# A change to a kernel

A Trainium2 kernel in raw Bass for eight cores. Each change is traced through the code before it is run; then its result is given, and at the end why.

## The inputs

From the reference program:

~~~python
D_MODEL = 1024
BATCH = 1
SEQ = 4096
DEPTH = 1
GRID_W = 64
CTX_LEN = 256
D_MIX = D_MODEL
D_A = D_MIX // 2
D_B = D_MIX - D_A
CHUNK = 128
SGU_GROUPS = 4
SGU_CH = D_A // SGU_GROUPS
NA_HEAD_DIM = 64
NA_HEADS = D_B // NA_HEAD_DIM
WIN_R = 8
WIN_C = 16
D_IN = 3 * D_A + 4 * D_B
BRANCH_WIDTHS = (D_A, D_A, D_A, D_B, D_B, D_B, D_B)
SPLIT_POINTS = tuple(int(s) for s in np.cumsum(BRANCH_WIDTHS)[:-1])
KV_START = 3 * D_A + D_B
KV_END = 3 * D_A + 3 * D_B
EPS = 1e-6
NEG_INF = -1e30
kernel_name = "hybrid_sgu_natten_prefix_block"
_drawn_inputs = setup_inputs
def setup_inputs(seed: int = 0) -> dict:
    key = jax.random.key(seed)
    ks = jax.random.split(key, 16)
    f32 = jnp.float32
    nrm = lambda k, shape: jax.random.normal(k, shape, dtype=f32)
    return {
        "x": nrm(ks[0], (BATCH, SEQ, D_MODEL)),
        "c": nrm(ks[1], (BATCH, D_MODEL)),
        "ctx": nrm(ks[2], (BATCH, CTX_LEN, D_MODEL)),
        "c_ctx": nrm(ks[3], (D_MODEL,)),
        "w_ada": nrm(ks[4], (DEPTH, D_MODEL, 3 * D_MODEL)) * (0.5 * D_MODEL ** -0.5),
        "b_ada": nrm(ks[5], (DEPTH, 3 * D_MODEL)) * 0.02,
        "norm_g": 1.0 + 0.02 * nrm(ks[6], (DEPTH, D_MODEL)),
        "w_in": nrm(ks[7], (DEPTH, D_MODEL, D_IN)) * D_MODEL ** -0.5,
        "sgu_norm_g": 1.0 + 0.02 * nrm(ks[8], (DEPTH, D_A)),
        "w_spatial": nrm(ks[9], (DEPTH, SGU_GROUPS, CHUNK, CHUNK)) * CHUNK ** -0.5,
        "b_spatial": nrm(ks[10], (DEPTH, SGU_GROUPS, CHUNK)) * 0.02,
        "q_norm_g": 1.0 + 0.02 * nrm(ks[11], (DEPTH, NA_HEAD_DIM)),
        "k_norm_g": 1.0 + 0.02 * nrm(ks[12], (DEPTH, NA_HEAD_DIM)),
        "rpb": nrm(ks[13], (DEPTH, NA_HEADS, 2 * WIN_R - 1, 2 * WIN_C - 1)) * 0.02,
        "w_out": nrm(ks[14], (DEPTH, D_MIX, D_MODEL)) * D_MIX ** -0.5,
    }
def setup_inputs(seed=0):
    import zlib
    import numpy as np
    out = dict(_drawn_inputs(seed))
    spreads = {}
    factors = {'ctx': 5.773,
     'b_ada': 6.379,
     'norm_g': 8.0,
     'sgu_norm_g': 8.0,
     'b_spatial': 8.0,
     'q_norm_g': 8.0,
     'k_norm_g': 8.0,
     'rpb': 8.0}
    for name, (base, spread) in spreads.items():
        noise = np.random.default_rng([zlib.crc32(name.encode()), seed]).standard_normal(out[name].shape)
        drawn = base * np.exp(spread * noise) if base else spread * noise
        out[name] = __import__('jax').numpy.asarray(drawn.astype(out[name].dtype))
    for name, factor in factors.items():
        out[name] = (out[name] * factor).astype(out[name].dtype)
    return out
~~~

## The kernel

This version passes the check below. Parts that the changes do not touch are left out, as marked.

~~~python
from contextlib import ExitStack
import numpy as np
import concourse.bass as bass
from concourse import mybir
F32 = mybir.dt.float32
F32R = mybir.dt.float32r
ACT = mybir.ActivationFunctionType
ALU = mybir.AluOpType
AX = mybir.AxisListType
CORES = 8
P = 128
D = 1024
KT = D // P
SEQ, CTX = 4096, 256
DA = 512
# ... lines 16 to 25 left out
TILES = LT + CTX // P
# ... lines 27 to 41 left out
FIRST = OT
# ... lines 43 to 45 left out
LATE_WEIGHTS = 7
BRING = 4
PAIRS = 8 // 2
PRING = 4
SRING, AHEAD = 3, 3
V_STORES = 4
NKV, NIN, NW = 2 * KT, 7 * KT, 9 * KT
# ... lines 53 to 58 stand in the diff
FIRST_K, FIRST_V = (7, 5, 0, 1), (6, 2, 3)
COL_BANKS, TOK_BANKS = (0, 1, 2, 3), (4, 5, 6, 7)
B_SCORE = (2, 0)
B_PT, B_O = 4, (6, 7)
B_OUT = ((2, 3), (0, 1), (4, 5), (6, 7))
HALF = KT // 2
STEPS = [[(k, c) for c in range(4)] for k in range(HALF)] + [[(k, c) for k in range(HALF, KT)] for c in range(4)]
# ... lines 66 to 76 left out
def build_program(nc):
# ... lines 78 to 85 left out
    w_d = inp("weights", [NW, P, DA])
# ... lines 87 to 95 left out
    def sb(name, shape, dt=F32, stack=es):
        return stack.enter_context(nc.sbuf_tensor(name, shape, dt))
    def overlay(name, *stages):
        made, most = [], 0
        for stage in stages:
            with ExitStack() as here:
                made.append([sb(n, s, dt, here) for n, s, dt in stage])
            most = max(most, sum(int(np.prod(s[1:])) for _, s, _ in stage))
        sb(name, [P, most])
        return made
    def sem(name):
        return es.enter_context(nc.semaphore(name))
    ident = sb("ident", [P, P])
# ... lines 109 to 115 left out
    x_sumsq, x_meansq, x_rstd = (sb(n, [P, TILES]) for n in ("x_sumsq", "x_meansq", "x_rstd"))
    h_sumsq, h_meansq, h_rstd = (sb(n, [P, 2, H]) for n in ("h_sumsq", "h_meansq", "h_rstd"))
    v_sumsq, v_meansq, v_rstd = (sb(n, [P, OT, GROUPS]) for n in ("v_sumsq", "v_meansq", "v_rstd"))
    least, den, rden_col = sb("least", [P, SRING]), sb("den", [P, 2, H]), sb("rden_col", [P, H])
    bias, mask = [sb(f"bias{i}", [P, KEYS]) for i in range(BRING)], [sb(f"mask{i}", [P, LAT]) for i in range(2)]
    w_a = sb("w_a", [P, KT, 2, DA], F32R)
    raw = [sb(f"w_raw{i}", [P, DA]) for i in range(RAW)]
# ... lines 123 to 129 stand in the diff
    (w_b,), (q,), out_bufs = overlay(
        "at_queries", [("w_b", [P, KT, 2, DA], F32R)], [("q", [P, 2, H, NG, P], F32R)],
        [(f"x_res{i}", [P, D], F32) for i in range(OT)] + [(f"result{i}", [P, DA], F32) for i in range(4)])
    x_res, result = out_bufs[:OT], out_bufs[OT:]
    x_t, (sg_T,) = overlay("at_silu", [(f"x_t{i}", [P, D], F32) for i in range(2)],
                           [("silu_gT", [P, GROUPS, OWN], F32)])
    (cond_st, *mod_part), (qkn0, qkn1, _, squares), at_scores = overlay(
# ... lines 137 to 140 left out
    (normed_first, _, x_third, _, normed_second, _, x_fourth), streaming, spreading, gating, attending = overlay(
# ... lines 142 to 165 left out
    banks = es.enter_context(nc.psum_tensor("banks", [P, 8, DA], F32))
    bank_pairs = banks[:].rearrange("p b c -> p (b c)")
# ... lines 168 to 175 left out
    vwin_in = [[sem(f"v_win_in{i}_{j}") for j in range(LC)] for i in range(2)]
    bias_in = [sem(f"bias_in{i}") for i in range(BRING)]
    mask_in = [sem(f"mask_in{i}") for i in range(2)]
    xres_in, y_out = sem("x_res_in"), [sem(f"y_out{i}") for i in range(4)]
    ident_cleared, ident_ready, half_ready = sem("ident_cleared"), sem("ident_ready"), sem("half_ready")
    consts_ready, cond_tanhed, cond_cleared, cond_made, picked, pick_made = (
        sem(n) for n in ("consts_ready", "cond_tanhed", "cond_cleared", "cond_made", "picked", "pick_made"))
    mods_summed, mods_taken, mods_turned, cols_made = (
# ... lines 184 to 190 stand in the diff
    k_done, v_done, q_done = sem("k_done"), sem("v_done"), sem("q_done")
    squared, summed, meaned, rooted, qk_normed = (sem("qk_squared"), sem("qk_summed"), sem("qk_meaned"),
                                                  sem("qk_rooted"), sem("qk_normed"))
    turned, turned_hi, turned_split = sem("qk_turned"), sem("qk_turned_hi"), sem("qk_turned_split")
    v_copied, q_copied = sem("v_copied"), sem("q_copied")
    gb_done, gb_tanhed, gb_silued = sem("gb_done"), sem("gb_tanhed"), sem("gb_silued")
    va_done, va_gelued, va_squared, va_meaned, va_rooted, va_normed = (
# ... lines 198 to 204 left out
        sem(n) for n in ("gate_tanhed", "gate_cond_ready", "gate_used", "gate_summed",
                         "gate_spread", "gate_made"))
# ... lines 207 to 213 left out
    product, gated, result_ready = sem("product"), sem("gated"), sem("result_ready")
    def w_slot(n):
        if n < NKV:
            return (w_b if n % 2 else w_a)[:, n // 2]
        return w_a[:, n % KT]
    def x_place(t):
        return {2: x_third, 3: x_fourth}.get(t, x_t[t % 2])
# ... lines 221 to 233 stand in the diff
        if n in POOL_SPLITS:
            return w_split_pool, n - POOL_SPLITS.start + 1
        return w_split, n + 1 - (len(POOL_SPLITS) if n >= POOL_SPLITS.stop else 0)
    mod_places = banks[:, B_MOD, 2 * P:2 * P + 2], banks[:, B_MOD, 2 * P + 2:2 * P + 4]
    def h_seq(t, half):
        return KT + 2 * (t - FIRST) + half
    def h_parts(t, half):
        ks = slice(4 * half, 4 * half + 4)
        return s_hi[t % 2][:, ks], s_lo[t % 2][:, ks]
    def three_products(bank, left, right, first, last):
        nc.tensor.matmul(bank, left[0], right[0], start=first, stop=False)
        nc.tensor.matmul(bank, left[0], right[1], start=False, stop=False)
        return nc.tensor.matmul(bank, left[1], right[0], start=False, stop=last)
    def sides(parity):
        return (slice(0, DH), slice(DH, P))[::1 - 2 * parity]
    def key_places(t, parity):
# ... lines 250 to 252 left out
        return banks[rows, turn_bank(t)].rearrange("p (h c) -> p h c", h=H // 2), rows, hi, lo
    def query_piece(t, parity, row):
        rows, _ = sides(parity)
        groups, at = slice(t // 2 * 2, t // 2 * 2 + 2), slice(2 * (t % 2) + row, P, GR)
        src = banks[rows, TOK_BANKS[t]].rearrange("p (h r b c) -> p h r b c", h=H // 2, r=2, b=2)[:, :, row]
        return src, rows, *(q[rows, part, parity:H:2, groups, at] for part in range(2))
    def group_tokens(ap, g):
        rg, half = divmod(g, 2)
        rows = ap[:, :, rg * GR * GW:(rg + 1) * GR * GW].rearrange("p a (r c) -> p a r c", c=GW)
        return rows[:, :, :, half * HC:(half + 1) * HC]
    with es, nc.Block() as block:
        @block.sync
# ... lines 265 to 271 stand in the diff
            def load_columns(t):
                if t == FIRST:
                    sp.wait_ge(x_turned, 2)
                else:
                    sp.wait_ge(h_made, h_seq(t, 0))
                sp.dma_start(x_cols[:], x_cols_d[t - FIRST]).then_inc(columns_in, 16)
            def load_mod(j):
                if j >= 3:
                    sp.wait_ge(mods_summed, j - 2)
                sp.dma_start(w_mod[j % 3][:].rearrange("p k c -> p (k c)"), wmod_d[j]).then_inc(wmod_in[j % 3], 16)
# ... lines 282 to 285 left out
            def store_v(t):
                sp.wait_ge(v_copied, t + 1)
                for half in range(2):
                    for r in range(2):
                        at = r * GW + half * TPAD
                        sp.dma_start(v_d[half, SLOT_OF[t] + r], v_sb[t % 2][at:at + KC, :]).then_inc(v_out[t % 2], 16)
            sp.dma_start(cols[:], cols_d).then_inc(cols_in, 16)
# ... lines 293 to 304 stand in the diff
            load_x(FIRST + 2)
            load_columns(FIRST + 1)
            for t in range(LATE):
                store_v(t)
            for t in range(LATE, TILES):
                if FIRST + 1 < t + 2 < TILES:
                    load_columns(t + 2)
                if FIRST + 2 < t + 3 < TILES:
                    load_x(t + 3)
                if t < LT:
                    store_v(t)
                if t - LATE < NG:
                    g = t - LATE
# ... lines 318 to 324 stand in the diff
            sp.dma_start(sgu_bc[:], sgu_d.to_broadcast([P, DA])).then_inc(spatial_in, 16)
            for n in range(NKV, NKV + KT):
                load_w(n)
            sp.wait_ge(v_done, TILES)
            sp.dma_start(gate_cond[:], cond_d.to_broadcast([P, D])).then_inc(gate_cond_in, 16)
            for b in range(2):
                sp.wait_ge(v_out[b], V_STORES * 16 * LT // 2)
# ... lines 332 to 414 left out
        def _(pool):
            nc.gpsimd.memset(ident[:], 0.0).then_inc(ident_cleared, 1)
            nc.gpsimd.memset(minus_half[:], -0.5).then_inc(half_ready, 1)
            pool.wait_ge(ident_cleared, 1)
            nc.gpsimd.affine_select(out=ident[:], in_=ident[:], compare_op=ALU.not_equal, fill=1.0, base=0,
                                    pattern=[[-1, P]], channel_multiplier=1).then_inc(ident_ready, 1)
# ... lines 421 to 424 left out
            def root_x(t):
                pool.wait_ge(x_meaned, t + 1)
                nc.gpsimd.tensor_tensor(x_rstd[:, t:t + 1], x_meansq[:, t:t + 1], minus_half[:, 0:1],
                                        ALU.pow).then_inc(x_rooted, 1)
# ... lines 429 to 443 left out
            def split_w(n):
                pool.wait_ge(w_hi, n + 1)
                w = w_slot(n)
                nc.gpsimd.tensor_tensor(w[:, 1, :], raw[n % RAW][:], w[:, 0, :].bitcast(F32), ALU.subtract
                                        ).then_inc(w_split_pool, 1)
            for t in range(OT):
                root_heads(TILES + t)
            for n in POOL_SPLITS:
                split_w(n)
# ... lines 453 to 464 left out
            for c in range(GROUPS):
                pool.wait_ge(ga_silued, c + 1)
                pool.wait_ge(branch_used, GROUPS)
                nc.gpsimd.tensor_tensor(branch[c][:], branch[c][:], mixed[:, c, :], ALU.mult
# ... lines 469 to 472 left out
        def _(pe):
            def turn_x(t, half):
                if half == 0:
                    pe.wait_ge(*x_norm_count(t))
                if t == LATE:
                    pe.wait_ge(*taken(0, half))
                for k in range(4):
                    at = (4 * half + k) * P
                    last = nc.tensor.transpose(banks[:, B_X[t][half], k * P:(k + 1) * P],
                                               normed_place(t)[:, at:at + P], ident[:])
                last.then_inc(x_turned, 1)
            def spread_rstd(t):
                pe.wait_ge(x_rooted, t + 1)
                if t > FIRST:
                    pe.wait_ge(h_made, h_seq(t, 0))
                nc.tensor.transpose(banks[:, B_RSTD, 0:P], x_rstd[:, t:t + 1].to_broadcast([P, P]), ident[:]
                                    ).then_inc(rstd_spread, 1)
            def tile_product(t, bank, weights, k):
                rows = slice(t * P, (t + 1) * P) if t < OT else slice(0, P)
                left = ((act_hi, act_lo) if t < OT else (s_hi[t % 2], s_lo[t % 2]))
                return three_products(banks[:, bank], [a[:, k, rows] for a in left],
                                      [weights[:, k, 0, :], weights[:, k, 1, :]], k == 0, k == KT - 1)
            def turn_heads(i, bank):
                pe.wait_ge(qk_normed, i + 1)
                for k in range(H // 2):
                    at = slice(k * P, (k + 1) * P)
                    last = nc.tensor.transpose(banks[:, bank, at], qkn[i % 2][:, at], ident[:])
                last.then_inc(turned, 1)
            def turn_keys(t):
                if t < 2:
                    pe.wait_ge(v_copied, t + 2)
                elif t == 2:
                    pe.wait_ge(qk_normed, FIRST)
# ... lines 506 to 515 stand in the diff
                else:
                    pe.wait_ge(cols_made, j)
                pe.wait_ge(wmod_in[j % 3], 16 * (j // 3 + 1))
                for k in range(KT):
                    rows = slice(k % QUADS * (P // QUADS), (k % QUADS + 1) * (P // QUADS))
                    last = nc.tensor.matmul(banks[rows, B_MOD, 0:2 * P], cond_st[:, k, :], w_mod[j % 3][:, k, :],
                                            start=(k < QUADS), stop=(k >= KT - QUADS))
                last.then_inc(mods_summed, 1)
            def turn_mods(j):
                if j == 0:
                    pe.wait_ge(pick_made, 1)
                pe.wait_ge(mods_taken, j + 1)
                for s in range(2):
# ... lines 529 to 537 stand in the diff
                for weights, first_banks, done in ((w_a, FIRST_K, k_done), (w_b, FIRST_V, v_done)):
                    for t, bank in enumerate(first_banks):
# ... lines 540 to 547 stand in the diff
                pe.wait_ge(qk_normed, t - 1 if t >= FIRST + 2 else FIRST_K.index(k_bank(t)) + 1)
                for k in range(KT):
                    last = tile_product(t, k_bank(t), w_a, k)
                last.then_inc(k_done, 1)
                if key_turns(t, "k") is not None:
                    turn_keys(key_turns(t, "k"))
            def values(t):
# ... lines 555 to 558 left out
                for k in range(KT):
                    last = tile_product(t, v_bank(t), w_b, k)
                last.then_inc(v_done, 1)
                if key_turns(t, "v") is not None:
# ... lines 563 to 570 left out
            def block_of_products(n, block_banks, by_tokens, free, done, between=lambda step: None):
                for step, pairs in enumerate(STEPS):
                    for k, c in pairs:
# ... lines 574 to 582 left out
                        last = three_products(banks[:, block_banks[c]], left, right, k == 0, k == KT - 1)
# ... lines 584 to 606 left out
            def spread_gate():
                pe.wait_ge(gate_summed, 1)
                pe.wait_ge(ua_gelued, 2)
                for i in range(KT):
                    last = nc.tensor.transpose(bank_pairs[:, i * P:(i + 1) * P],
                                               gate_col[:, i:i + 1].to_broadcast([P, P]), ident[:])
                last.then_inc(gate_spread, 1)
            block_of_products(NKV + 2 * KT, TOK_BANKS, True, lambda t: pe.wait_ge(turned_split, TILES + t + 1), va_done)
            def mix(step):
# ... lines 616 to 618 left out
                for t in range(OT):
                    pe.wait_ge(va_normed, t + 1)
                    for g in range(GROUPS):
                        at = slice(g * P, (g + 1) * P)
                        last = nc.tensor.matmul(banks[:, TOK_BANKS[t], at], v_gate[:, t, at], ws_T[:, g, :],
# ... lines 624 to 647 left out
            def turn_probs(t):
# ... lines 649 to 654 left out
                for j, (first, n) in enumerate(CHUNKS):
                    at = B_PT * DA + j * P
                    last = nc.tensor.transpose(bank_pairs[0:n, at:at + P], scores[t % SRING][:, first:first + n], ident[:])
                last.then_inc(p_turned, 1)
            def sum_values(u):
# ... lines 660 to 670 left out
                for j, (_, n) in enumerate(CHUNKS):
                    if j < LC and pair == 0:
                        pe.wait_ge(vwin_in[g % 2][j], 16 * (g // 2 + 1))
                    for parity in range(2):
                        t, h = 2 * u + parity, 2 * pair + parity
                        v = v_win[g % 2][j][0:n, h * DH:(h + 1) * DH] if j < LC else v_ctx[:, j - LC, h * DH:(h + 1) * DH]
                        last = nc.tensor.matmul(banks[parity * DH:(parity + 1) * DH, B_O[g % 2], at], v,
                                                p_T[t % PRING][0:n, j, :], start=(j == 0), stop=(j == len(CHUNKS) - 1))
                last.then_inc(summed_v, 1)
            def turn_denominators(g):
# ... lines 681 to 685 left out
                for a in range(GROUPS):
                    at = slice(a * P, (a + 1) * P)
                    last = nc.tensor.transpose(banks[:, B_O[1 - g % 2], at], rden[:, at], ident[:])
                last.then_inc(recip_turned, 1)
            def out_products(i, half, second):
                rows = slice(i * P, (i + 1) * P)
                n0 = NIN + second * KT + half * (KT // 2)
                for j in range(KT // 2):
# ... lines 694 to 697 left out
                    last = three_products(banks[:, B_OUT[i][half]], (act_hi[:, k, rows], act_lo[:, k, rows]),
# ... lines 699 to 742 left out
        def _(act):
            def round_w(n):
                act.wait_ge(raw_in[n % RAW], 16 * (n // RAW + 1))
                if n >= NKV + KT:
                    before, k = divmod(n - NKV - KT, KT)
                    if k < KT - 1 or n >= NIN + KT:
                        act.wait_ge(w_used, (KT - 1) * before + k + 1)
                    else:
                        act.wait_ge((q_done, gb_done, va_done, ua_done, ga_done)[before], GROUPS)
                elif n >= NKV:
                    act.wait_ge(k_done, TILES)
# ... lines 754 to 767 stand in the diff
                    act.wait_ge(mods_turned, j - 1)
                nc.scalar.activation(mod_part[j % 2][:], banks[:, B_MOD, 0:2 * P], ACT.Copy).then_inc(mods_taken, 1)
            def tanh_cond():
                act.wait_ge(cols_in, 16)
                nc.scalar.activation(cond_tanh[:], cols[:, C_COND:C_COND + 2 * KT], ACT.Tanh, scale=0.5
                                     ).then_inc(cond_tanhed, 1)
            def take_x(t, half):
                act.wait_ge(x_turned, 2 * t + half + 1)
                nc.scalar.activation(xn_T[:, 4 * half:4 * half + 4, t * P:(t + 1) * P],
                                     banks[:, B_X[t][half]].rearrange("p (k c) -> p k c", k=4), ACT.Copy
                                     ).then_inc(x_taken_act, 1)
            def make_first_h(j):
                act.wait_ge(cols_made, j + 1)
                if j == 0:
                    for half in range(2):
                        act.wait_ge(*taken(FIRST - 1, half))
                if j >= 2:
                    act.wait_ge(h_split, j - 1)
                nc.scalar.activation(hf[j % 2][:, 0:FIRST * P], xn_T[:, j, :], ACT.Identity, scale=a_col[:, 0, j:j + 1],
                                     bias=b_col[:, 0, j:j + 1]).then_inc(h_made, 1)
                act.wait_ge(h_made, j + 1)
                nc.scalar.activation(act_hi[:, j, 0:FIRST * P], hf[j % 2][:, 0:FIRST * P], ACT.Copy
                                     ).then_inc(h_rounded, 1)
# ... lines 791 to 800 left out
            def square_heads(i):
                if i < TILES:
                    act.wait_ge(k_done, i + 1)
                    bank = k_bank(i)
                else:
                    act.wait_ge(q_done, i - TILES + 1)
                    bank = TOK_BANKS[i - TILES]
                if i:
                    act.wait_ge(summed, i)
                nc.scalar.activation(squares[:], banks[:, bank], ACT.Square).then_inc(squared, 1)
            def copy_v(t):
# ... lines 812 to 814 left out
                nc.scalar.activation(v_sb[t % 2][:] if t < LT else v_ctx[:, t - LT, :], banks[:, v_bank(t)],
                                     ACT.Copy).then_inc(v_copied, 1)
            def round_keys(t):
                act.wait_ge(turned, t + 1)
                for parity in range(2):
                    src, rows, hi, _ = key_places(t, parity)
                    nc.scalar.activation(hi, src, ACT.Identity, scale=cols[rows, C_GK:C_GK + 1]).then_inc(turned_hi, 1)
            def round_queries(t):
                act.wait_ge(turned, TILES + t + 1)
                for parity in range(2):
                    for row in range(2):
                        src, rows, hi, _ = query_piece(t, parity, row)
# ... lines 827 to 849 stand in the diff
                if j + 1 < KT:
                    take_mods(j + 1)
            square_x(FIRST)
            square_x(FIRST + 1)
            square_heads(0)
            square_heads(1)
            copy_v(0)
# ... lines 857 to 866 left out
            for t in range(FIRST, TILES):
# ... lines 868 to 870 left out
                if t + 2 < TILES:
                    square_x(t + 2)
                square_heads(t)
                if key_turns(t, "k") is not None:
                    round_keys(key_turns(t, "k"))
                if t == TILES - 1:
                    for k in range(4):
                        round_w(NKV + k)
                copy_v(t)
                if key_turns(t, "v") is not None:
                    round_keys(key_turns(t, "v"))
            round_keys(TILES - 1)
            for k in range(4, KT):
                round_w(NKV + k)
            act.wait_ge(gate_cond_in, 16)
            nc.scalar.activation(gate_tanh[:], gate_cond[:], ACT.Tanh, scale=0.5).then_inc(gate_tanhed, 1)
            n = NKV + KT
            for k in range(HALF):
                round_w(n + k)
            for t in range(OT):
                square_heads(TILES + t)
            for step in range(HALF):
                for t in QUERY_TURNS.get(step, ()):
                    round_queries(t)
                for k in (2 * step, 2 * step + 1):
                    round_w(n + HALF + k)
            n += KT
            for c in range(GROUPS):
                act.wait_ge(gb_done, c + 1)
                nc.scalar.activation(sg_T[:, c, :], banks[:, COL_BANKS[c]], ACT.Tanh, scale=0.5).then_inc(gb_tanhed, 1)
            for k in range(HALF, KT):
                round_w(n + k)
            n += KT
            for k in range(HALF):
                round_w(n + k)
            for t in range(OT):
                act.wait_ge(va_done, t + 1)
                nc.scalar.activation(v_gate[:, t, :], banks[:, TOK_BANKS[t]], ACT.Gelu).then_inc(va_gelued, 1)
# ... lines 909 to 913 left out
                for g in range(GROUPS):
                    at = slice(g * P, (g + 1) * P)
                    last = nc.scalar.activation(squares[:, at], v_gate[:, t, at], ACT.Square,
                                                accum_out=v_sumsq[:, t, g:g + 1])
                last.then_inc(va_squared, 1)
            for k in range(HALF, KT):
                round_w(n + k)
            n += KT
            for k in range(HALF):
                round_w(n + k)
            for c in range(GROUPS):
                act.wait_ge(ua_done, c + 1)
                act.wait_ge(mix_biased, OT)
                nc.scalar.activation(branch[c][:], banks[:, COL_BANKS[c]], ACT.Gelu).then_inc(ua_gelued, 1)
            for k in range(HALF, KT):
                round_w(n + k)
            n += KT
            def exp_item(t):
# ... lines 932 to 936 left out
                nc.scalar.activation(scores[s][:], scores[s][:], ACT.Exp, scale=-1.0,
                                     bias=least[:, s:s + 1], accum_out=den[:, g % 2, h:h + 1]
                                     ).then_inc(exped, 1)
            def copy_probs(t):
# ... lines 941 to 946 left out
                nc.scalar.activation(p_T[t % PRING][0:rows, 0:LC, :],
                                     banks[0:rows, B_PT].rearrange("p (j c) -> p j c", j=LC), ACT.Copy
                                     ).then_inc(p_copied_a, 1)
            def tanh_gate(c):
                act.wait_ge(ga_done, c + 1)
                act.wait_ge(branch_used, c + 1)
                nc.scalar.activation(branch[c][:], banks[:, TOK_BANKS[c]], ACT.Tanh, scale=0.5
                                     ).then_inc(ga_tanhed, 1)
            def round_outa(c):
                act.wait_ge(outa_made, c + 1)
                act.wait_ge(ga_done, GROUPS)
                nc.scalar.activation(act_hi[:, c, :], branch[c][:], ACT.Copy).then_inc(outa_rounded, 1)
            for k in range(HALF):
                round_w(n + k)
# ... lines 961 to 969 left out
            for t in range(AHEAD + GROUPS, ITEMS + AHEAD):
# ... lines 971 to 973 left out
                if 0 <= t - LATE_WEIGHTS < HALF:
                    round_w(NIN + HALF + t - LATE_WEIGHTS)
                if t >= H + 5 and t % H == 5:
                    g = t // H - 1
                    act.wait_ge(outb_made, g + 1)
                    nc.scalar.activation(group_tokens(act_hi[:, 4:8], g), group_tokens(sg_T[:], g), ACT.Copy
                                         ).then_inc(outb_rounded, 1)
            act.wait_ge(outb_made, NG)
            nc.scalar.activation(group_tokens(act_hi[:, 4:8], NG - 1), group_tokens(sg_T[:], NG - 1), ACT.Copy
                                 ).then_inc(outb_rounded, 1)
            for n in range(NIN + KT, NW):
                round_w(n)
        @block.vector
        def _(dve):
            def split_w(n):
                dve.wait_ge(w_hi, n + 1)
                w = w_slot(n)
# ... lines 991 to 1000 stand in the diff
                dve.wait_ge(x_turned, 2 * t + 2)
                nc.vector.tensor_copy(xn_T[:, 4:KT, t * P:(t + 1) * P],
                                      banks[:, B_X[t][1]].rearrange("p (k c) -> p k c", k=4)).then_inc(x_taken_dve, 1)
            def modulate(t, half):
                s, c = h_seq(t, half), int(t >= LT)
                dve.wait_ge(columns_in, 16 * (t - FIRST + 1))
                dve.wait_ge(rstd_spread, t - FIRST + 1)
                dve.wait_ge(h_split, s - 1)
                for k in range(4):
                    j, at = 4 * half + k, slice(k * P, (k + 1) * P)
                    last = nc.vector.scalar_tensor_tensor(
                        out=hf[s % 2][:, at], in0=x_cols[:, j], scalar=a_col[:, c, j:j + 1],
                        in1=banks[:, B_RSTD, 0:P], op0=ALU.mult, op1=ALU.mult)
                last.then_inc(h_made, 1)
            def split_h(t, half):
# ... lines 1016 to 1018 left out
                for k in range(4):
                    j, at = 4 * half + k, slice(k * P, (k + 1) * P)
                    last = nc.vector.scalar_tensor_tensor(
                        out=lo[:, k], in0=hf[s % 2][:, at], scalar=b_col[:, c, j:j + 1], in1=hi[:, k].bitcast(F32),
                        op0=ALU.add, op1=ALU.subtract)
                last.then_inc(h_split, 1)
            def sum_heads(i):
# ... lines 1026 to 1028 left out
                nc.vector.tensor_reduce(h_sumsq[:, i % 2], squares[:].rearrange("p (h d) -> p h d", h=H), AX.X, ALU.add
# ... lines 1030 to 1033 left out
                nc.vector.tensor_scalar(h_meansq[:, i % 2], h_sumsq[:, i % 2], 1.0 / DH, EPS, ALU.mult, ALU.add).then_inc(meaned, 1)
            def norm_heads(i):
                bank = k_bank(i) if i < TILES else TOK_BANKS[i - TILES]
# ... lines 1037 to 1039 left out
                nc.vector.tensor_tensor(
                    qkn[i % 2][:].rearrange("p (h d) -> p h d", h=H), banks[:, bank].rearrange("p (h d) -> p h d", h=H),
                    h_rstd[:, i % 2].unsqueeze(2).to_broadcast([P, H, DH]), ALU.mult).then_inc(qk_normed, 1)
            def split_keys(t):
                for parity in range(2):
                    src, rows, hi, lo = key_places(t, parity)
                    dve.wait_ge(turned_hi, 2 * t + parity + 1)
                    last = nc.vector.scalar_tensor_tensor(
                        out=lo, in0=src, scalar=cols[rows, C_GK:C_GK + 1], in1=hi.bitcast(F32),
                        op0=ALU.mult, op1=ALU.subtract)
                last.then_inc(turned_split, 1)
            def split_queries(t):
                for parity in range(2):
                    dve.wait_ge(turned_hi, 2 * (TILES + t) + parity + 1)
                    for row in range(2):
                        src, rows, hi, lo = query_piece(t, parity, row)
                        for b in range(2):
                            last = nc.vector.scalar_tensor_tensor(
                                out=lo[:, :, b], in0=src[:, :, b], scalar=gq[rows], in1=hi[:, :, b].bitcast(F32),
                                op0=ALU.mult, op1=ALU.subtract)
                last.then_inc(turned_split, 1)
            def make_cols(j):
                dve.wait_ge(mods_turned, j + 1)
                shift, scale = mod_places
# ... lines 1064 to 1076 stand in the diff
            nc.vector.scalar_tensor_tensor(out=cond_st[:, :, 0:2].rearrange("p k c -> p c k"), in0=halves(cond_tanh[:]),
                                           scalar=1.0, in1=halves(cols[:, C_COND:C_COND + 2 * KT]), op0=ALU.add,
                                           op1=ALU.mult).then_inc(cond_made, 1)
            dve.wait_ge(ident_ready, 1)
            nc.vector.tensor_reduce(pick[:], ident[:].rearrange("p (q c) -> p c q", q=QUADS)[:, 0:2, :], AX.X, ALU.add
                                    ).then_inc(picked, 1)
            dve.wait_ge(picked, 1)
            nc.vector.tensor_scalar(pick[:], pick[:], 0.5, None, ALU.mult).then_inc(pick_made, 1)
            dve.wait_ge(cols_in, 16)
            nc.vector.tensor_scalar(scale1[:], cols[:, C_SCALE:C_SCALE + KT], 1.0, None, ALU.add)
# ... lines 1087 to 1115 stand in the diff
            for half in range(2):
                modulate(FIRST, half)
            sum_heads(1)
            for half in range(2):
                split_h(FIRST, half)
            norm_heads(0)
            norm_heads(1)
# ... lines 1123 to 1128 left out
            for t in range(FIRST, TILES):
# ... lines 1130 to 1135 left out
                if t + 2 < TILES:
                    mean_x(t + 2)
                sum_heads(t)
                if key_turns(t, "k") is not None:
# ... lines 1140 to 1143 left out
                if t == TILES - 1:
                    for k in range(4):
                        split_w(NKV + k)
                if key_turns(t, "v") is not None:
                    split_keys(key_turns(t, "v"))
            split_keys(TILES - 1)
            for k in range(4, KT):
                split_w(NKV + k)
            dve.wait_ge(gate_tanhed, 1)
            nc.vector.scalar_tensor_tensor(out=gate_cond[:], in0=gate_tanh[:], scalar=1.0, in1=gate_cond[:],
                                           op0=ALU.add, op1=ALU.mult).then_inc(gate_cond_ready, 1)
            dve.wait_ge(gate_cond_ready, 1)
            def sum_gate(k):
                dve.wait_ge(wgate_in[k % 2], 16 * (k // 2 + 1))
                nc.vector.tensor_tensor_reduce(
                    out=w_gate[k % 2][:], in0=w_gate[k % 2][:], in1=gate_cond[:], scale=0.5, scalar=0.0,
                    op0=ALU.mult, op1=ALU.add, accum_out=gate_col[:, k:k + 1]).then_inc(gate_used, 1)
            for k in range(HALF):
                split_w(NKV + KT + k)
# ... lines 1163 to 1174 left out
            split_w(NKV + KT + HALF)
            split_queries(1)
            split_w(NKV + KT + HALF + 1)
            norm_heads(TILES + 3)
            split_queries(2)
            split_w(NKV + KT + HALF + 2)
            split_w(NKV + KT + HALF + 3)
            split_queries(3)
            for c in range(GROUPS):
                dve.wait_ge(gb_tanhed, c + 1)
                nc.vector.scalar_tensor_tensor(out=sg_T[:, c, :], in0=sg_T[:, c, :], scalar=1.0,
                                               in1=banks[:, COL_BANKS[c]], op0=ALU.add, op1=ALU.mult
                                               ).then_inc(gb_silued, 1)
            n = NKV + 3 * KT
            for k in range(HALF):
                split_w(n + k)
                sum_gate(HALF + k)
            dve.wait_ge(gate_used, KT)
            nc.vector.tensor_tensor(gate_col[:], gate_col[:], cols[:, C_GATE:C_GATE + KT], ALU.add
                                    ).then_inc(gate_summed, 1)
            def mean_values(t):
                dve.wait_ge(va_squared, t + 1)
                nc.vector.tensor_scalar(v_meansq[:, t], v_sumsq[:, t], 1.0 / P, EPS, ALU.mult, ALU.add
                                        ).then_inc(va_meaned, 1)
            def norm_values(t):
                dve.wait_ge(va_rooted, t + 1)
                for g in range(GROUPS):
                    at = slice(g * P, (g + 1) * P)
                    last = nc.vector.scalar_tensor_tensor(out=v_gate[:, t, at], in0=v_gate[:, t, at],
                                                          scalar=v_rstd[:, t, g:g + 1], in1=sgu_bc[:, at],
                                                          op0=ALU.mult, op1=ALU.mult)
# ... lines 1206 to 1212 left out
            for k in range(HALF, KT):
                split_w(n + k)
            n += KT
            for k in range(2):
                split_w(n + k)
            for t in range(OT):
                dve.wait_ge(mix_done, t + 1)
                nc.vector.tensor_tensor(mixed[:, :, t * P:(t + 1) * P],
                                        banks[:, TOK_BANKS[t]].rearrange("p (g c) -> p g c", g=GROUPS), bs_bc[:],
                                        ALU.add).then_inc(mix_biased, 1)
            for k in range(2, HALF):
                split_w(n + k)
            dve.wait_ge(mix_biased, OT)
            for c in range(GROUPS):
                dve.wait_ge(ua_gelued, c + 1)
                nc.vector.scalar_tensor_tensor(out=mixed[:, c, :], in0=branch[c][:], scalar=0.5,
                                               in1=mixed[:, c, :], op0=ALU.mult, op1=ALU.mult).then_inc(branch_used, 1)
            split_w(n + HALF)
            dve.wait_ge(gate_spread, 1)
            nc.vector.tensor_copy(gate_bc[:], bank_pairs[:, 0:D]).then_inc(gate_made, 1)
            for k in range(HALF + 1, KT):
                split_w(n + k)
            n += KT
            def add_bias(t):
# ... lines 1237 to 1243 left out
                nc.vector.tensor_tensor_reduce(
                    out=scores[s][:], in0=bank_pairs[:, at:at + KEYS], in1=bias[t % BRING][:], scale=1.0,
                    scalar=HIGHEST, op0=ALU.add, op1=ALU.min, accum_out=least[:, s:s + 1]
                ).then_inc(added, 1)
            def copy_probs(t):
# ... lines 1249 to 1253 left out
                nc.vector.tensor_copy(p_T[t % PRING][:, LC:, :],
                                      banks[:, B_PT + 1, 0:CTX].rearrange("p (j c) -> p j c", j=2)
                                      ).then_inc(p_copied_d, 1)
            def silu_gate(c):
                dve.wait_ge(ga_tanhed, c + 1)
                nc.vector.scalar_tensor_tensor(out=branch[c][:], in0=branch[c][:], scalar=1.0,
                                               in1=banks[:, TOK_BANKS[c]], op0=ALU.add, op1=ALU.mult
# ... lines 1261 to 1265 left out
            for k in range(HALF):
                split_w(n + k)
# ... lines 1268 to 1276 left out
            def invert(g):
# ... lines 1278 to 1282 left out
                nc.vector.tensor_scalar(rden[:].rearrange("p (h d) -> p h d", h=H),
                                        rden_col[:].unsqueeze(2).to_broadcast([P, H, DH]), 0.5, None, ALU.mult
                                        ).then_inc(recip_ready, 1)
            def by_group(bank):
                return banks[:, bank].rearrange("p (a c r) -> p a r c", a=GROUPS, r=GR)
            def scale_gate(g):
                dve.wait_ge(recip_turned, g + 1)
                gate = group_tokens(sg_T[:], g)
                nc.vector.tensor_tensor(gate, by_group(B_O[1 - g % 2]), gate, ALU.mult).then_inc(gate_scaled, 1)
            def gate_outputs(g):
# ... lines 1293 to 1295 left out
                nc.vector.tensor_tensor(out, by_group(B_O[g % 2]), out, ALU.mult).then_inc(outb_made, 1)
# ... lines 1297 to 1301 left out
            for t in range(AHEAD + GROUPS, ITEMS + AHEAD):
# ... lines 1303 to 1305 left out
                if 1 <= t - LATE_WEIGHTS <= HALF:
                    split_w(NIN + HALF + t - LATE_WEIGHTS - 1)
# ... lines 1308 to 1318 left out
            for n in range(NIN + KT, NW):
                split_w(n)
            dve.wait_ge(xres_in, 16 * OT)
            for r in range(2 * OT):
# ... lines 1323 to 1327 left out
                nc.vector.tensor_tensor(result[r % 4][:], banks[:, B_OUT[i][half]], gate_bc[:, at], ALU.mult
                                        ).then_inc(gated, 1)
                dve.wait_ge(gated, r + 1)
                nc.vector.tensor_tensor(result[r % 4][:], result[r % 4][:], x_res[i][:, at], ALU.add
# ... lines 1332 to 1340 left out
        rg, half = divmod(g, 2)
# ... lines 1342 to 1356 left out
def kernel(x, c, ctx, c_ctx, w_ada, b_ada, norm_g, w_in, sgu_norm_g, w_spatial, b_spatial, q_norm_g, k_norm_g, rpb,
# ... lines 1358 to 1365 left out
    both = lambda v: np.tile(f(v)[0], 2)[:, None]
# ... lines 1367 to 1375 left out
    weights = np.concatenate([np.stack([k_b, v_b], axis=1).reshape(2 * KT, P, DA), q_b, g_b, v_a, u_a, g_a, out])
    shared = {
        "cols": cols, "cond": cond, "w_mod": w_mod, "w_gate": w_gate, "weights": weights,
# ... lines 1379 to 1384 left out
    for core in range(CORES):
# ... lines 1386 to 1388 left out
        table_rows = [list(range(TR)) for _ in range(NG // 2)]
# ... lines 1390 to 1399 left out
~~~

## The check

Each version is built for the chip and then run in the instruction-level simulator with its race detector on. The run must end, and the outputs must be finite and agree with the reference within bounds. A version can fail by a data race, a semaphore race, a deadlock, NaN or inf, wrong values, a read of memory that it has not written, or a refusal by the build. The simulator fills memory that was never written with NaN and refuses most reads of bytes that still belong to an earlier tile.

## Change 1, to the kernel above

~~~diff
--- before.py
+++ after.py
@@ -53,6 +53,7 @@
 C_NORM, C_SHIFT, C_SCALE, C_GATE, C_COND, C_GQ, C_GK, NCOL = (*(i * KT for i in range(5)), 6 * KT, 6 * KT + 1, 6 * KT + 2)
 SLOT_OF = [GR + 2 * i for i in range(OT)] + [0, 2, GR + ROWS, GR + ROWS + 2]
 B_MOD, QUADS = 4, 4
+B_WARM, WARM_UP, WARM_ON = 6, 24, 4
 B_X = ((7, 1), (0, 5), (2, 3), (6, 1))
 B_RSTD = 4
 B_TURN = (1, 2, 3)
@@ -123,7 +124,6 @@
     act_hi, act_lo = sb("act_hi", [P, KT, OWN], F32R), sb("act_lo", [P, KT, OWN], F32R)
     v_ctx = sb("v_ctx", [P, CTX // P, DA])
     gate_bc = sb("gate_bc", [P, D])
-    square_out = gate_bc
     (*w_mod, xn_T), (k_T,) = overlay(
         "at_keys", [(f"w_mod{i}", [P, KT, 2 * P], F32) for i in range(3)] + [("xn_T", [P, KT, FIRST * P], F32)],
         [("k_T", [P, H, SLOTS * GW + CTX], F32R)])
@@ -184,7 +184,6 @@
         sem(n) for n in ("mods_summed", "mods_taken", "mods_turned", "cols_made"))
     w_hi, w_split, w_split_pool, w_used = sem("w_hi"), sem("w_split"), sem("w_split_pool"), sem("w_used")
     x_squared, x_meaned, x_rooted, x_normed = sem("x_squared"), sem("x_meaned"), sem("x_rooted"), sem("x_normed")
-    x_squared_dve, x1_normed = sem("x_squared_dve"), sem("x1_normed")
     columns_in, rstd_spread = sem("x_columns_in"), sem("x_rstd_spread")
     x_turned, x_taken_act, x_taken_dve = sem("x_turned"), sem("x_taken_act"), sem("x_taken_dve")
     h_made, h_rounded, h_split = sem("h_made"), sem("h_rounded"), sem("h_split")
@@ -221,13 +220,11 @@
     def x_arrived(t):
         return (x_in[t], 16) if t < FIRST else (x_in[t % 2], 16 * (t // 2))
     def x_norm_count(t):
-        return (x1_normed, 1) if t == 1 else (x_normed, max(t, 1))
+        return x_normed, t + 1
     def taken(t, half):
         if t < 2:
             return x_taken_act, 2 * t + half + 1
         return (x_taken_dve, t - 1) if half else (x_taken_act, t + 3)
-    def x_square_count(t):
-        return t + 1 - (t >= 1) - (t >= 3)
     def normed_place(t):
         return (normed_first, normed_second, x_third, x_fourth)[t]
     def split_count(n):
@@ -265,7 +262,7 @@
         def _(sp):
             def load_x(t):
                 if t >= FIRST + 2:
-                    sp.wait_ge(x_squared, x_square_count(t - 2))
+                    sp.wait_ge(x_squared, t - 1)
                 elif t >= FIRST:
                     sp.wait_ge(*x_norm_count(t - FIRST))
                 sp.dma_start(x_place(t)[:], x_d[t]).then_inc(x_arrived(t)[0], 16)
@@ -293,12 +290,11 @@
             for t in range(FIRST):
                 load_x(t)
             load_mod(0)
-            load_mod(1)
             for j in range(KT):
                 load_w(2 * j)
                 load_w(2 * j + 1)
-                if j + 2 < KT:
-                    load_mod(j + 2)
+                if j + 1 < KT:
+                    load_mod(j + 1)
             load_x(FIRST)
             load_columns(FIRST)
             load_x(FIRST + 1)
@@ -318,7 +314,7 @@
                     at = g // 2 * (H * TR * TW) + TPAD + WC - 1 - g % 2 * (WC // 2)
                     sp.dma_start(table_d[g].rearrange("q n c -> n q c"),
                                  bass.AP(rpb_d.tensor, at, [[TW, H * TR], [-1, HC], [1, KC]])).then_inc(table_out, 16)
-            sp.wait_ge(x_squared, TILES - 2)
+            sp.wait_ge(x_squared, TILES)
             sp.dma_start(ws_T[:].rearrange("p g c -> p (g c)"), ws_d).then_inc(spatial_in, 16)
             sp.dma_start(bs_bc[:].rearrange("p g c -> p (g c)"), bs_d.to_broadcast([P, GROUPS * P])
                          ).then_inc(spatial_in, 16)
@@ -506,10 +502,9 @@
                 else:
                     pe.wait_ge(turned_split, t - 2)
                 turn_heads(t, turn_bank(t))
-            pe.wait_ge(ident_ready, 1)
-            for t in range(FIRST):
-                for half in range(2):
-                    turn_x(t, half)
+            def warm(count):
+                for _ in range(count):
+                    nc.tensor.matmul(banks[:, B_WARM, 0:P], ident[:], ident[:], start=True, stop=True)
             def sum_mods(j):
                 if j == 0:
                     pe.wait_ge(cond_made, 1)
@@ -529,9 +524,17 @@
                     last = nc.tensor.matmul(mod_places[s], mod_part[j % 2][:, s * P:(s + 1) * P], pick[:],
                                             start=True, stop=True)
                 last.then_inc(mods_turned, 1)
-            for j in range(2):
-                sum_mods(j)
-                turn_mods(j)
+            pe.wait_ge(ident_ready, 1)
+            warm(WARM_UP)
+            for t in range(FIRST - 1):
+                for half in range(2):
+                    turn_x(t, half)
+                warm(WARM_ON)
+            sum_mods(0)
+            for half in range(2):
+                turn_x(FIRST - 1, half)
+            turn_mods(0)
+            warm(WARM_ON)
             for j in range(KT):
                 pe.wait_ge(w_split, 2 * j + 2)
                 pe.wait_ge(h_split, j + 1)
@@ -540,8 +543,17 @@
                         last = tile_product(t, bank, weights, j)
                         if j == KT - 1:
                             last.then_inc(done, 1)
-                    if j + 2 < KT:
-                        (sum_mods if weights is w_a else turn_mods)(j + 2)
+                        if j == 0 and weights is w_a:
+                            if t == 1:
+                                sum_mods(1)
+                            if t == 2:
+                                turn_mods(1)
+                        if j == 0 and weights is w_b and t == 1:
+                            sum_mods(2)
+                    if 0 < j < KT - 2 and weights is w_a:
+                        sum_mods(j + 2)
+                    if j < KT - 2 and weights is w_b:
+                        turn_mods(j + 2)
                     if j == KT - 1 and weights is w_a:
                         spread_rstd(FIRST)
             def keys(t):
@@ -754,14 +766,10 @@
                 nc.scalar.activation(w_slot(n)[:, 0, :], raw[n % RAW][:], ACT.Copy).then_inc(w_hi, 1)
             def square_x(t):
                 act.wait_ge(*x_arrived(t))
-                if t >= 2:
-                    act.wait_ge(x_squared, x_square_count(t) - 1)
+                if t:
+                    act.wait_ge(x_squared, t)
                 nc.scalar.activation(junk[:], x_place(t)[:], ACT.Square, accum_out=x_sumsq[:, t:t + 1]
                                      ).then_inc(x_squared, 1)
-            def norm_x(t):
-                act.wait_ge(x_rooted, t + 1)
-                nc.scalar.activation(normed_place(t)[:], x_place(t)[:], ACT.Copy, scale=x_rstd[:, t:t + 1]
-                                     ).then_inc(x_normed, 1)
             def take_mods(j):
                 act.wait_ge(mods_summed, j + 1)
                 if j >= 2:
@@ -827,23 +835,23 @@
                         last = nc.scalar.activation(hi, src, ACT.Identity, scale=gq[rows])
                     last.then_inc(turned_hi, 1)
             tanh_cond()
-            square_x(0)
-            norm_x(0)
-            square_x(2)
-            norm_x(2)
-            take_x(0, 0)
-            norm_x(3)
-            take_x(0, 1)
-            take_x(1, 0)
-            take_x(1, 1)
+            for t in range(FIRST):
+                square_x(t)
+            for t in range(2):
+                for half in range(2):
+                    take_x(t, half)
+            take_mods(0)
             take_x(2, 0)
+            round_w(0)
             take_x(3, 0)
-            take_mods(0)
             make_first_h(0)
+            round_w(1)
             take_mods(1)
-            round_w(0)
-            round_w(1)
-            for j in range(1, KT):
+            for n in (2, 3):
+                round_w(n)
+            make_first_h(1)
+            take_mods(2)
+            for j in range(2, KT):
                 make_first_h(j)
                 round_w(2 * j)
                 round_w(2 * j + 1)
@@ -991,10 +999,7 @@
                 nc.vector.tensor_tensor(w[:, 1, :], raw[n % RAW][:], w[:, 0, :].bitcast(F32), ALU.subtract
                                         ).then_inc(w_split, 1)
             def mean_x(t):
-                if t in (1, 3):
-                    dve.wait_ge(x_squared_dve, 1 + t // 2)
-                else:
-                    dve.wait_ge(x_squared, x_square_count(t))
+                dve.wait_ge(x_squared, t + 1)
                 nc.vector.tensor_scalar(x_meansq[:, t:t + 1], x_sumsq[:, t:t + 1], 1.0 / D, EPS,
                                         ALU.mult, ALU.add).then_inc(x_meaned, 1)
             def take_x(t):
@@ -1064,13 +1069,10 @@
                 nc.vector.tensor_scalar(b_col[:, :, j], shift, cols[:, C_SHIFT + j:C_SHIFT + j + 1], None, ALU.add)
                 nc.vector.tensor_scalar(a_col[:, :, j], scale, scale1[:, j:j + 1],
                                         cols[:, C_NORM + j:C_NORM + j + 1], ALU.add, ALU.mult).then_inc(cols_made, 1)
-            def square_x(t):
-                dve.wait_ge(*x_arrived(t))
-                if t > 1:
-                    dve.wait_ge(x_squared_dve, 1)
-                nc.vector.tensor_tensor_reduce(
-                    out=square_out[:], in0=x_place(t)[:], in1=x_place(t)[:], scale=1.0, scalar=0.0, op0=ALU.mult,
-                    op1=ALU.add, accum_out=x_sumsq[:, t:t + 1]).then_inc(x_squared_dve, 1)
+            def norm_x(t):
+                dve.wait_ge(x_rooted, t + 1)
+                nc.vector.tensor_scalar(normed_place(t)[:], x_place(t)[:], x_rstd[:, t:t + 1], None, ALU.mult
+                                        ).then_inc(x_normed, 1)
             dve.wait_ge(cond_tanhed, 1)
             dve.wait_ge(cond_cleared, 1)
             halves = lambda ap: ap.rearrange("p (c k) -> p c k", c=2)
@@ -1087,29 +1089,33 @@
             nc.vector.tensor_scalar(gq[:], cols[:, C_GQ:C_GQ + 1], -DH ** -0.5, None, ALU.mult
                                     ).then_inc(consts_ready, 1)
             mean_x(0)
-            square_x(1)
             mean_x(1)
-            dve.wait_ge(x_rooted, 2)
-            nc.vector.tensor_scalar(normed_place(1)[:], x_place(1)[:], x_rstd[:, 1:2], None, ALU.mult
-                                    ).then_inc(x1_normed, 1)
-            mean_x(2)
-            square_x(3)
-            mean_x(3)
+            for t in range(FIRST):
+                norm_x(t)
+                if t + 2 < FIRST:
+                    mean_x(t + 2)
             take_x(2)
-            take_x(3)
             dve.wait_ge(consts_ready, 1)
             make_cols(0)
+            take_x(3)
+            split_w(0)
             for j in range(KT):
                 dve.wait_ge(h_rounded, j + 1)
                 own = slice(0, FIRST * P)
                 nc.vector.tensor_tensor(act_lo[:, j, own], hf[j % 2][:, own], act_hi[:, j, own].bitcast(F32),
                                         ALU.subtract).then_inc(h_split, 1)
                 if j == 0:
+                    split_w(1)
                     make_cols(1)
-                split_w(2 * j)
-                split_w(2 * j + 1)
-                if 0 < j < KT - 1:
-                    make_cols(j + 1)
+                    split_w(2)
+                    split_w(3)
+                if j == 1:
+                    make_cols(2)
+                if j > 1:
+                    split_w(2 * j)
+                    split_w(2 * j + 1)
+                    if j + 1 < KT:
+                        make_cols(j + 1)
             mean_x(FIRST)
             mean_x(FIRST + 1)
             sum_heads(0)
~~~

### Trace

1. The diff, hunk by hunk.
 - Constants: adds `B_WARM, WARM_UP, WARM_ON = 6, 24, 4`, which names PSUM bank 6.
 - Buffers: `square_out`, an alias of `gate_bc`, goes.
 - Semaphores: `x_squared_dve` and `x1_normed` go.
 - Counts: `x_norm_count(t)` becomes `(x_normed, t + 1)`, and `x_square_count` goes.
 - SP: `load_x` waits for `x_squared` at `t - 1`. `load_mod(1)` moves behind the first two weights, and later blocks load `j + 1`. The wait before `ws_T` becomes `TILES`.
 - PE: adds `warm`, moves `sum_mods(0)` ahead of the last x turn, and moves sums 1 and 2 into the first product trip.
 - ACT: squares all four first tiles, loses `norm_x`, and gets a new order of takes and roundings.
 - DVE: gains `norm_x`, loses `square_x`, and gets a new order of `make_cols` and `split_w`.

2. Square and norm counts. ACT issues `square_x(0..3)`, so `x_squared` reaches 4, and each trip after the first waits for `t`. DVE `mean_x(t)` waits for `t + 1`. DVE `norm_x(t)` waits for `x_rooted >= t + 1`, and the pool's `root_x` waits for `x_meaned >= t + 1`. Do the means come early enough? The order is mean 0, mean 1, norm 0, mean 2, norm 1, mean 3, norm 2, norm 3, so each mean precedes its norm. `load_x(6)` waits for `x_squared >= 5`, the square of tile 4, which used the same `x_t[0]`. The count is right.

3. New operands. DVE `norm_x` is a `tensor_scalar` from SBUF to SBUF with a `[P, 1]` scalar, which the vector engine takes. `warm` multiplies the fp32 `ident` by itself into 128 fp32 columns of one bank. `ident` was written by the pool, and `pe.wait_ge(ident_ready, 1)` stands in front. Both are legal and initialised.

4. PE order at the start:
 - `warm(24)` writes bank 6.
 - `turn_x` for t = 0, 1, 2 writes banks (7, 1), (0, 5), (2, 3), with four warms after each.
 - `sum_mods(0)` writes bank 4.
 - `turn_x(3, 0)` writes bank 6 and `turn_x(3, 1)` writes bank 1.
 - `turn_mods(0)` writes bank 4.
 - `warm(4)` writes bank 6, columns 0 to 127.

 `FIRST` equals `OT`. `normed_place` and `FIRST_K` hold four entries, so `FIRST - 1` is 3 and `B_X[3][0]` is 6. The early warms land before tile 3 is turned, and the Trainium skill's TensorE page states that matmuls start and complete in program order, so they leave nothing behind in bank 6 that matters. The last four land after it.

5. Who reads tile 3's bank 6? `taken(3, 0)` is `(x_taken_act, 6)`. The reader is ACT `take_x(3, 0)`, which waits for `x_turned >= 7` and copies all 512 columns of `banks[:, 6]` into `xn_T[:, 0:4, 384:512]`.

6. Does anything make the last `warm(4)` come after that copy? `warm` has no wait. In front of it, `turn_mods(0)` waits for `pick_made >= 1` and `mods_taken >= 1`. ACT issues `take_x(0, 0)`, `(0, 1)`, `(1, 0)`, `(1, 1)`, `take_mods(0)`, `take_x(2, 0)`, `round_w(0)`, `take_x(3, 0)`. The increment of `mods_taken` to 1 belongs to `take_mods(0)`, three ACT instructions earlier than the read of bank 6. `pick_made` comes from DVE's work on `ident` and says nothing of ACT's `take_x(3, 0)`. In `turn_x(3)`, the waits are `x_normed >= 4` and, if `LATE` is 3, `taken(0, half)`, meaning `x_taken_act` 1 and 2. Neither covers count 6.

7. Could a later wait rescue it? `make_first_h(0)` waits for `taken(3, 0)` and thereby gates the first products through `h_split`. That wait protects the K and V products in bank 6 (`FIRST_V[0]` is 6), but it lies behind `warm(4)` in PE's program. So the PE writes and the ACT read of one bank are ordered in neither direction. `x_turned >= 7` only orders the transpose before the read.

8. What happens then. ACT still has `take_x(2, 0)` and `round_w(0)` to do while PE needs two halves and a few small matmuls, so the warm can land before or during the copy. If before, columns 0 to 127 hold the identity in place of x's block k = 0 for tile 3. If during, the Trainium skill's PSUM page calls a TensorE write and a ScalarE read of one bank and quadrant at one time a collision error. Either way the accesses are unordered.

9. Remaining waits, for a deadlock that would come sooner. `take_mods(0)` needs `mods_summed` 1, and PE reaches `sum_mods(0)` after tile 2, with `load_mod(0)` issued. DVE `take_x(2)` needs `x_turned` 6, and `make_cols(0)` needs `mods_turned` 1, which PE gives without waiting for DVE's `take_x(3)`. `split_w(0)` meets ACT's `round_w(0)`. DVE's first trip needs `h_rounded` 1. ACT's `make_first_h(0)` needs `cols_made` 1 and `x_taken_dve` 2, both issued. `split_w(1)` gives `w_split` 2, and PE starts j = 0. `sum_mods(1)` needs `cols_made` 1, and `turn_mods(1)` needs ACT's `take_mods(1)`, which comes before weights 2 and 3. `sum_mods(2)` needs `cols_made` 2, which DVE's `make_cols(1)` provides.

10. Middle and last trips. At PE j = 2, `sum_mods(4)` needs `cols_made` 4: DVE `make_cols(3)` needs `mods_turned` 4, given by `turn_mods(3)` at j = 1, after ACT's `take_mods(3)` in its j = 2 trip. At j = 5 the sum is 7, and at j = 6 none remain, so all eight are made once. No cycle appears in the printed lines.

11. Weighing. Counts, operands and the handshake hold. The closing `warm(WARM_ON)` overwrites bank 6 while `take_x(3, 0)` is still owed its data, with no semaphore between them on any schedule. Wrong values would follow too, but the detector should meet the unordered PSUM accesses first. The forecast is a data race on bank 6.

Verdict before the run: it fails with a data race (chance of passing: 4 in 100).

### Result

The version failed with a data race.

~~~text
PsumBankConflict: PSUM bank conflict (core 0): Activation READ(banks) and the earlier PE WRITE(banks) both use PSUM bank 6, partitions 0-31, and nothing orders them: the earlier instruction is PE instruction #82 and engine Activation is only synchronized with PE instructions through #72.
Prior Instruction I-727 :  PE Matmult out=[dt.float32@banks_set+3072:[[4096, 128], [1, 128]]] in=[dt.float32@ident_set:[[128, 128], [1, 128]], dt.float32@ident_set:[[128, 128], [1, 128]]] start_tensor_calc=True stop_tensor_calc=True tile_size=(128, 128) tile_position=(0, 0) 
Current Instruction I-2971 : ACT Activation wait:S[x_turned]>=7 out=[dt.float32@xn_T_set+384:[[4096, 128], [512, 4], [1, 128]]] in=[dt.float32@banks_set+3072:[[4096, 128], [1, 512]], 0, 1, 0] func=ActivationFunctionType.Copy  update:S[x_taken_act]++1
~~~

## Trying a fix

Steps 4 to 6 found this fault. PE #82 is the fourth closing `warm` matmul after `turn_mods(0)`; #72 ends `turn_x(3, 0)`, the seventh `x_turned`. The Activation read is `take_x(3, 0)`. PE must wait for its count, `x_taken_act` at 6, before that warm.

~~~diff
--- before.py
+++ after.py
@@ -535,4 +535,5 @@
                 turn_x(FIRST - 1, half)
             turn_mods(0)
+            pe.wait_ge(*taken(FIRST - 1, 0))
             warm(WARM_ON)
             for j in range(KT):
~~~

`taken(3, 0)` is `x_taken_act` at 6, raised by the very read of bank 6 that the message names, so the closing matmuls now follow it. The earlier warms precede the transpose in PE order. The copy needs only transposes already issued and `round_w(0)`, whose weight is loaded without PE's help, so no cycle arises in the printed lines. A second ordering fault in the reordered takes or in the overlays remains the risk. Chance of passing: 86 in 100.

The patched version passed the check.

The run confirms that the added wait orders the closing `warm` behind `take_x(3, 0)`; it was not run on a chip. It cures the fault and gives up the overlap of that `warm` with `take_x(2, 0)`, `round_w(0)` and the copy. Issuing it before `turn_x(FIRST - 1, half)` would also order it. The forecast's "needs only transposes" omits `take_mods(0)`, and that the weight comes "without PE's help" guesses at left-out `load_w`.

## Why change 1 failed

The deciding rule is the Trainium skill's PSUM page's: two engines on one bank and quadrant need an order. Before the change PE had no filler there: its next writes to that bank were the first value products, behind `h_split` and so behind `make_first_h(0)`, which waits for both halves of tile 3. A chip is exposed too (not run): overlap is a collision error, and a warm landing first leaves the identity in columns 0 to 127.

The trace in hindsight. The forecast was right. Step 6 decided it: the `mods_taken` increment stands three ACT instructions before the read of bank 6. Step 5 had named the reader and its wait. Step 7 rightly found that the `taken(3, 0)` wait inside `make_first_h(0)` comes too late for the warm. One detail of step 7 is false: it speaks of K and V products in bank 6, but `FIRST_K` is `(7, 5, 0, 1)`, so of the first products only V's tile 0 uses bank 6. The conclusion of the step does not depend on it. One item of step 1 is also false: `sum_mods(2)` was already in the first product trip, after its K products, and the change moves it into the V products; only sum 1 is newly brought into that trip. The race does not turn on it. Step 6 hedges on `LATE`, whose value is left out; either value leaves `x_taken_act` 6 uncovered. The first result settles the race, while the freedom from deadlock argued in steps 9 and 10 is supported only by the patched version, which keeps those waits and that order and adds one wait on PE.

To carry over. When filler matmuls are added to keep PE busy, check for each call that every other engine's access to the same bank and quadrant is ordered against it: what comes before the call must be covered by a wait PE has already passed, and data still to be read there must not be overwritten; a bank free before its transpose is not free after it.
